# A change to a kernel

A Trainium2 kernel in raw Bass. Each change is traced through the code before it is run; then its result is given, and at the end why.

## The inputs

From the reference program:

~~~python
D_MODEL = 1024
BATCH = 1
SEQ = 512
DEPTH = 1
MEM_LEN = 256
FOX_HEADS = 8
FOX_HEAD_DIM = 64
DSA_HEADS = 8
DSA_HEAD_DIM = 64
IDX_HEADS = 8
IDX_DIM = 64
MEM_HEADS = 4
MEM_HEAD_DIM = 128
BRANCH_WIDTH = 512
N_BRANCHES = 3
D_FF = 2816
ROPE_THETA = 10000.0
Q_BLOCK = 128
TOPK_MAX = 256
EPS = 1e-6
SPLIT_SIZES = (
    BRANCH_WIDTH, BRANCH_WIDTH, BRANCH_WIDTH,
    FOX_HEADS,
    BRANCH_WIDTH, DSA_HEAD_DIM, DSA_HEAD_DIM,
    IDX_HEADS * IDX_DIM, IDX_DIM, IDX_HEADS,
    BRANCH_WIDTH,
    N_BRANCHES * D_MODEL,
)
SPLIT_POINTS = tuple(int(v) for v in np.cumsum(SPLIT_SIZES)[:-1])
D_IN = int(sum(SPLIT_SIZES))
D_MIX = D_MODEL
C_CONV = D_MIX // 2
C_POOL = D_MIX - C_CONV
CONV_HEADS = 8
CONV_WIDTH = 31
POOL_WINDOWS = (2, 4, 8, 16)
N_POOL_GROUPS = len(POOL_WINDOWS)
POOL_GROUP = C_POOL // N_POOL_GROUPS
D_IN_2 = 2 * C_CONV + C_POOL
D_FF_2 = ((8 * D_MODEL // 3 + 255) // 256) * 256
RMS_EPS = 1e-6
LN_EPS = 1e-5
_drawn_inputs = setup_inputs
def setup_inputs(seed=0):
    out = dict(first_inputs(seed))
    for name, value in second_inputs(seed + 1).items():
        if name != "x":
            out[name + "_2"] = value
    return out
def setup_inputs(seed=0):
    import zlib
    import numpy as np
    out = dict(_drawn_inputs(seed))
    spreads = {}
    factors = {'ffn1_norm': 4.72,
     'mix_norm': 4.511,
     'mem_norm': 8.0,
     'fox_q_norm': 8.0,
     'fox_k_norm': 8.0,
     'dsa_q_norm': 8.0,
     'dsa_k_norm': 8.0,
     'mem_q_norm': 8.0,
     'mem_k_norm': 8.0,
     'ffn2_norm': 6.614,
     'b_in_2': 38.186,
     'b_dw_2': 20.163,
     'ln_g_2': 84.683,
     'ln_b_2': 200.0,
     'g_mix_2': 8.0,
     's_pool_2': 8.0,
     'g_ffn_2': 8.0}
    for name, (base, spread) in spreads.items():
        noise = np.random.default_rng([zlib.crc32(name.encode()), seed]).standard_normal(out[name].shape)
        drawn = base * np.exp(spread * noise) if base else spread * noise
        out[name] = __import__('jax').numpy.asarray(drawn.astype(out[name].dtype))
    for name, factor in factors.items():
        out[name] = (out[name] * factor).astype(out[name].dtype)
    return out
~~~

## The kernel

This version passes the check below. Parts that the changes do not touch are left out, as marked.

~~~python
from contextlib import ExitStack
import numpy as np
import concourse.bass as bass
from concourse import mybir
ALU = mybir.AluOpType
ACT = mybir.ActivationFunctionType
F32 = mybir.dt.float32
F32R = mybir.dt.float32r
I32 = mybir.dt.int32
P = 128
D = 1024
S = 512
MEM = 256
DK = D // P
# ... lines 15 to 17 left out
HD = 64
MHEADS = 4
FF = 2816
FC = FF // P
QB = S // P
# ... lines 23 to 34 left out
RAW = 4
SPL = 2
IN_STEPS = (["ik"] + ["iq"] * 4 + ["fq"] * 4 + ["fk"] * 3 + ["fk", "km"] + ["fv", "km"] * 2 + ["fv", "km"]
            + ["fv", "vm"] + ["dk", "vm"] + ["dq", "vm"] * 2 + ["dq"] * 2 + ["mq"] * 4)
GATES = 3 * DK
N_GU, N_DN, N_IN, N_BR, N_WO, N_IN2, N_WO2 = 2 * FC, FC, len(IN_STEPS) + GATES, 12, 8, 12, 8
U_GU1 = 0
U_DN1 = U_GU1 + N_GU
U_IN = U_DN1 + N_DN
U_BR = U_IN + N_IN
U_WO = U_BR + N_BR
U_GU2 = U_WO + N_WO
U_DN2 = U_GU2 + N_GU
U_IN2 = U_DN2 + N_DN
U_WO2 = U_IN2 + N_IN2
U_GU3 = U_WO2 + N_WO2
U_DN3 = U_GU3 + N_GU
UNITS = U_DN3 + N_DN
# ... lines 53 to 61 left out
ITEMS = ([("idx", h, q, (q + 1) * P) for q in range(1, QB) for h in range(HEADS)]
# ... lines 63 to 79 left out
def build(nc, T):
    ctx = ExitStack()
    with ctx:
        base = [16512]
        def at(name, shape, dt, offset=None):
            size = int(np.prod(shape[1:])) * 4
            if offset is None:
                offset = base[0]
                base[0] += size + (-size) % 32
            return nc.alloc_sbuf_tensor_at(name, shape, dt, offset=offset)
        raw = at("raw_weights", [P, RAW, DK * P], F32)
        wh = at("weights_high", [P, SPL, DK * P], F32R)
        wl = at("weights_low", [P, SPL, DK * P], F32R)
# ... lines 93 to 96 left out
        big = base[0]
# ... lines 98 to 100 left out
        K2 = S * 4
# ... lines 102 to 111 left out
        tri = at("triangle", [P, S], F32, big + 26 * K2 + 1024)
# ... lines 113 to 128 left out
        wpool = at("pool_weights", [P, 4, P], F32, big + 32 * K2)
        vec = at("vectors", [P, NV], F32)
        ident = at("identity", [P, P], F32)
        ones = at("ones", [P, P], F32)
        bd = at("ones_by_head", [P, P], F32)
# ... lines 134 to 138 left out
        km = at("mem_k", [P, 4, MEM], F32)
        vm = at("mem_v", [P, MEM // P, BW], F32)
        iw = at("idx_weights", [P, QB, HEADS], F32)
        eps = at("epsilons", [P, 4], F32)
        forget = at("log_forget", [P, 2, QB, HEADS], F32)
# ... lines 144 to 150 stand in the diff
        def v(name, c=0):
            o = VEC_COLS[name][0] + c
            return vec[:, o:o + 1]
# ... lines 154 to 157 left out
                return gates_late[:, g - 15, :]
            return gates_last[:, g - 19, :] if g < 23 else gates_end[:, 0, :]
        mem_in = at("mem_in", [P, DK, MEM], F32, big + 29 * K2)
# ... lines 161 to 166 stand in the diff
        sel_at = [None, 0, 2 * P, 5 * P]
        bank = [ctx.enter_context(nc.psum_tensor(f"bank{i}", [P, S], F32)) for i in range(8)]
        sems = {}
        def sem(name):
            if name not in sems:
                sems[name] = ctx.enter_context(nc.semaphore(name))
            return sems[name]
        raw_loaded = [sem(f"raw_loaded{i}") for i in range(RAW)]
        high_done, low_done, unit_done = sem("high_done"), sem("low_done"), sem("unit_done")
        t_in, sq_in, rope_t = [tiles[i] for i in (0, 1, 2, 5)], tiles[3:5], tiles[7]
        soft, probs_t, fbias, cum = tiles[2:5], tiles[5:7], tiles[0:2], tiles[8]
        proj = [bank[0], bank[1], bank[7]]
        NORM = ("fq", "fk", "dk", "dq", "mq", "km")
        ROPE = ("iq", "ik", "dq", "dk")
        TURN = ("fv", "vm", "ik", "dk")
        INPUTS = ("ffn1", "mix", "ffn2", "mix2", "ffn3", "final")
        NORMS = ("ffn1", "mix", "mem", "ffn2", "mix2", "ln", "ffn3", "final")
        def fed(name, m):
# ... lines 185 to 190 stand in the diff
            return sum(k in kinds for k in steps[:j + 1])
        def chunk_of(steps, j):
            return steps[:j].count(steps[j])
        def tokens(kind):
            return MEM if kind in ("km", "vm") else S
        def heads(kind):
            return 1 if kind in ("mq", "km") else 2
        def chunk_id(n):
            kind, hd = ITEMS[n][:2]
            return {"fox": hd // 2, "dsa": 4 + hd // 2, "mem": 8 + hd}[kind]
# ... lines 201 to 205 left out
            return (och[:, c - 8, :], ocl[:, c - 8, :]) if c >= 8 else (xh[:, c, :], xl[:, c, :])
        SPLIT0 = max(GATE_STEP[-1] + 2, len(ITEMS) - 4)
# ... lines 208 to 214 stand in the diff
        def gates_at(n):
            return [g for g in range(GATES) if max(GATE_STEP[g] + 1, 0) == n]
        block = ctx.enter_context(nc.Block())
        @block.sync
        def _(sp):
            sp.dma_start(vec[:, :], T["vectors"]).then_inc(sem("vectors_loaded"), 16)
            for c in range(4):
                sp.dma_start(h[:, 2 * c:2 * c + 2, :], T["x_t"][:, 2 * c:2 * c + 2, :]).then_inc(sem(f"x_loaded{c}"), 16)
                if c < 2:
                    sp.dma_start(raw[:, c, :], T["weights"][c]).then_inc(raw_loaded[c], 16)
            for dst, src in ((ident, "identity"), (ones, "ones"), (bd, "ones_by_head"),
                             (rot, "rotate_halves"), (cmask, "causal_mask")):
                sp.dma_start(dst[:, :], T[src]).then_inc(sem("constants_loaded"), 16)
            for u in range(2, RAW):
                sp.dma_start(raw[:, u, :], T["weights"][u]).then_inc(raw_loaded[u], 16)
            sp.dma_start(pos[:, :], T["positions"]).then_inc(sem("positions_loaded"), 16)
            with sp.Fori(1, UNITS // RAW) as i:
                for s in range(RAW):
                    sp.wait_ge(low_done, i * RAW + (s - RAW + 1))
                    sp.dma_start(raw[:, s, :], T["weights"][bass.ds(i * RAW + s, 1)].rearrange("a p n -> p (a n)")
                                 ).then_inc(raw_loaded[s], 16)
            for m in range(DK):
                sp.wait_ge(sem("out_ready"), m + 1)
                sp.dma_start(T["out_t"][:, m, :], out_t[:, m, :]).then_inc(sem("out_stored"), 16)
# ... lines 239 to 249 stand in the diff
                w = slice(k * P, (k + 1) * P)
                pe.matmul(out, wh[:, u % SPL, w], rh, start=start, stop=False)
                pe.matmul(out, wl[:, u % SPL, w], rh, start=False, stop=False)
                return pe.matmul(out, wh[:, u % SPL, w], rl, start=False, stop=stop)
            def project(u, out, rh, rl, low_at, n=S):
                pe.wait_ge(low_done, low_at)
                for k in range(DK):
                    mm = products(out, u, k, rh[:, k, 0:n], rl[:, k, 0:n], k == 0, k == DK - 1)
                mm.then_inc(unit_done, 1)
            def spread_unit(name, u, rh, rl, low_at, first=False, last=False):
                pe.wait_ge(low_done, low_at)
# ... lines 261 to 264 left out
                mm.then_inc(unit_done, 1)
            def pair_start(name, u0, out0, out1):
                for k in range(DK + 3):
                    for unit, out, c in ((u0, out0, k), (u0 + 1, out1, k - 3)):
                        if not 0 <= c < DK:
                            continue
                        if c == 0:
                            pe.wait_ge(low_done, unit + 1)
                        if unit == u0:
                            pe.wait_ge(sem("input_low"), fed(name, c))
                            if c == 0 and name != "ffn1":
                                pe.wait_ge(sem("residual_added"), added(name, 1))
                        mm = products(out, unit, c, xh[:, c, :], xl[:, c, :], c == 0, c == DK - 1)
                        if c == DK - 1:
# ... lines 279 to 289 stand in the diff
                for b in range(QB):
                    mm = pe.matmul(bank[5][:, b * P:(b + 1) * P], root[:, 1, b:b + 1].to_broadcast([P, P]),
                                   ident[:, :], start=True, stop=True)
                mm.then_inc(sem("norm_spread"), 1)
            def gate_up(name, feed, u0):
                pair_start(feed, u0, bank[0][:, :], bank[1][:, :])
                project(u0 + 2, bank[2][:, :], xh, xl, u0 + 3)
                spread_factor(feed)
                project(u0 + 3, bank[3][:, :], xh, xl, u0 + 4)
                with pe.Fori(1, FC // 2) as i:
# ... lines 300 to 303 left out
            def down(name, feed, u0):
                pe.wait_ge(sem(f"{feed}_factor"), 1)
                pe.wait_ge(sem(f"{name}_banks"), FC)
                pe.wait_ge(sem(f"{name}_split"), FC)
                for f in range(2):
                    spread_unit(name, u0 + f, hh[:, f, :], hl[:, f, :], u0 + f + 1, first=(f == 0))
                with pe.Fori(0, (FC - 6) // 4) as i:
                    for c in range(4):
                        f = bass.ds(i * 4 + (c + 2), 1)
                        spread_unit(name, u0 + 2 + c, hh[:, f, :].rearrange("p a n -> p (a n)"),
                                    hl[:, f, :].rearrange("p a n -> p (a n)"), i * 4 + (u0 + c + 3))
                pe.wait_ge(sem(f"{name}_split"), FC + 1)
                for f in range(FC - 4, FC):
                    spread_unit(name, u0 + f, hh[:, f, :], hl[:, f, :], u0 + f + 1, last=(f == FC - 1))
            def stepped(fill):
                n_steps = len(IN_STEPS)
                for j in range(2, n_steps + FLUSH):
# ... lines 321 to 330 left out
                    else:
                        fill(FILLS[j - n_steps])
                    if j == 2:
                        spread_factor("mix")
                    for i in ((0, 1) if j == 2 else (j - 1,)):
                        if i >= n_steps:
                            continue
                        kind, n = IN_STEPS[i], tokens(IN_STEPS[i])
                        if kind in NORM:
                            k = upto_step(IN_STEPS, NORM, i)
# ... lines 341 to 353 stand in the diff
                            if k > 2:
                                pe.wait_ge(sem("in_turned_out"), k - 2)
                            lo = HD if kind in ("ik", "dk") else 0
                            for b in range(n // P):
# ... lines 358 to 379 stand in the diff
                        k = upto_step(IN_STEPS, ROPE, i)
                        pe.wait_ge(sem("in_taken"), i + 1)
                        if kind in NORM:
                            pe.wait_ge(sem("in_normed"), upto_step(IN_STEPS, NORM, i))
                        if k > 1:
                            pe.wait_ge(sem("in_roped"), k - 1)
                        m = HD if kind in ("dk", "ik") else P
                        pe.matmul(bank[3][0:m, :], rot[0:m, 0:m], t_in[i % 4][0:m, :], start=True, stop=True
                                  ).then_inc(sem("in_rotated"), 1)
                    if j == 4:
                        pe.wait_ge(sem("forget_logs"), 1)
                        pe.wait_ge(sem("triangle_loaded"), 16)
                        for b in range(QB):
                            mm = pe.matmul(bank[6][0:HEADS, b * P:S], forget[:, 0, b, :], tri[:, 0:S - b * P],
                                           start=(b == 0), stop=(b == QB - 1))
# ... lines 395 to 411 stand in the diff
                        mm.then_inc(sem("norm_spread"), 1)
            pe.wait_ge(sem("constants_loaded"), 16 * 5)
            gate_up("g1", "ffn1", U_GU1)
            down("g1", "ffn1", U_DN1)
            def gate_products():
                for g in range(GATES):
# ... lines 418 to 420 left out
                    for k in range(DK):
                        for part in range(3):
                            if k == 0 and part == 0:
                                pe.wait_ge(low_done, u + 1)
# ... lines 425 to 430 left out
                            if k == DK - 1 and part == 2:
                                mm.then_inc(unit_done, 1)
# ... lines 433 to 438 left out
            def scores(n):
                kind, hd, q, ext = ITEMS[n]
# ... lines 441 to 457 left out
            def fox_bias(hd):
                if hd:
                    pe.wait_ge(sem("bias_out"), hd)
                pe.matmul(bank[2][:, :], ident[0:HEADS, hd:hd + 1].to_broadcast([HEADS, P]), cum[0:HEADS, :],
                          start=True, stop=True).then_inc(sem("bias"), 1)
# ... lines 463 to 471 left out
            def weigh(n):
                kind, hd, q, ext = ITEMS[n]
# ... lines 474 to 485 left out
            pe.wait_ge(sem("in_normed"), upto_step(IN_STEPS, NORM, 99))
            pe.wait_ge(sem("in_roped"), upto_step(IN_STEPS, ROPE, 99))
            pe.wait_ge(sem("in_turned_out"), upto_step(IN_STEPS, TURN, 99))
            pe.wait_ge(sem("shared_keys"), 32)
            for n in range(len(ITEMS) + WEIGH_LAG):
                if n < len(ITEMS):
                    kind, hd, q, _ = ITEMS[n]
# ... lines 493 to 510 left out
            for m in range(DK):
                for n in range(3):
                    if n == 0 and m >= 2:
                        pe.wait_ge(sem("branches_read"), m - 1)
                    for k in range(BK):
                        b = (m * 3 + n) * BK + k
                        if b % DK == 0:
                            pe.wait_ge(low_done, U_BR + b // DK + 1)
# ... lines 519 to 523 left out
                        if b % DK == DK - 1:
                            mm.then_inc(unit_done, 1)
# ... lines 526 to 542 left out
            pe.wait_ge(sem("pool_weights_loaded"), 16)
# ... lines 544 to 571 left out
            pe.wait_ge(sem("residual_added"), added("final", 4))
            sums("final")
            pe.wait_ge(sem("residual_added"), added("final", 5))
            spread_factor("final")
        @block.scalar
        def _(act):
            def high(u, i=None):
                wait, trip = (lambda c: c) if i is None else (lambda c: i * 4 + c), u // RAW + 1
                act.wait_ge(raw_loaded[u % RAW], 16 * trip if i is None else i * 16 + 16 * trip)
                if u >= SPL or i is not None:
                    act.wait_ge(unit_done, wait(u - SPL + 1))
                act.copy(wh[:, u % SPL, :], raw[:, u % RAW, :]).then_inc(high_done, 1)
            def after(u, i=None):
                if u + SPL < UNITS:
                    high(u + SPL, i=i)
            def feed_chunk(name, gain, m):
                if gain:
                    act.activation(xh[:, m, :], h[:, m, :], ACT.Copy, scale=v(gain, m)).then_inc(sem("input_high"), 1)
                act.activation(tiles[m][:, :], h[:, m, :], ACT.Square).then_inc(sem("input_square"), 1)
            def feed_root(name, src, n=QB, count=D, bias=0):
# ... lines 592 to 599 stand in the diff
                n_steps = len(IN_STEPS)
                for j in range(n_steps + 1):
                    if j < n_steps:
                        after(U_IN + j)
                        if j == 0:
                            feed_root("mix", bank[4])
                        kind, n = IN_STEPS[j], tokens(IN_STEPS[j])
                        if kind in NORM:
                            k = upto_step(IN_STEPS, NORM, j)
                            act.wait_ge(sem("in_taken"), j + 1)
                            if k > 2:
                                act.wait_ge(sem("in_summed"), k - 2)
                            act.activation(sq_in[k % 2][:, 0:n], t_in[j % 4][:, 0:n], ACT.Square
                                           ).then_inc(sem("in_squared"), 1)
# ... lines 614 to 625 stand in the diff
                        act.wait_ge(sem("act_own"), 2)
                        act.activation(forget[:, 1], forget[:, 1], ACT.Exp, scale=-1.0).then_inc(sem("act_own"), 1)
                        act.wait_ge(sem("act_own"), 3)
                        act.activation(forget[:, 1], forget[:, 1], ACT.Ln, bias=eps[:, 3:4]
                                       ).then_inc(sem("forget_ln"), 1)
                    m = j - MEM_STEP
                    if 0 <= m < DK:
                        act.wait_ge(sem("mem_loaded"), 16)
                        act.activation(mem_h[:, m, :], mem_in[:, m, :], ACT.Copy, scale=v("mem_norm", m)
                                       ).then_inc(sem("mem_high"), 1)
                    if 0 <= m - 1 < DK:
# ... lines 637 to 644 stand in the diff
                            act.dma_start(t[HD:P, :], t[0:HD, :]).then_inc(sem("shared_keys"), 16)
            def gate_up(name, feed_name, u0):
                def pair(i):
                    for c in range(2):
                        after(u0 + 2 * c, i)
                        if c == 0 and i is None:
                            feed_root(feed_name, bank[4])
                            after(u0 + 1)
                        one = (0 if i is None else i * 2) + (c + 1)
                        act.wait_ge(sem(f"{name}_gate"), one)
                        act.activation(tiles[c][:, :], tiles[c][:, :], ACT.Silu).then_inc(sem(f"{name}_silu"), 1)
                        if c or i is not None:
                            after(u0 + 2 * c + 1, i)
                        act.wait_ge(sem(f"{name}_act"), one)
                        f = bass.ds(i * 2 + c, 1) if i is not None else slice(c, c + 1)
                        act.copy(hh[:, f, :].rearrange("p a n -> p (a n)"), tiles[2 + c][:, :]
                                 ).then_inc(sem(f"{name}_high"), 1)
# ... lines 662 to 672 stand in the diff
                if m % 2 == 0:
                    act.wait_ge(sem(f"x_loaded{m // 2}"), 16)
                feed_chunk("ffn1", "ffn1_norm", m)
# ... lines 676 to 678 left out
            act.wait_ge(sem("angles"), 1)
            act.activation(turns[:, :], ang[:, :], ACT.Abs).then_inc(sem("act_own"), 1)
            act.activation(sin[:, :], ang[:, :], ACT.Sin).then_inc(sem("sine"), 1)
# ... lines 682 to 692 stand in the diff
                    after(gate_unit(g))
                if n < N_IDX:
# ... lines 695 to 700 left out
                elif n < len(ITEMS):
                    ext, c = ITEMS[n][3], n % 4
                    act.wait_ge(sem("shifted"), n - N_IDX + 1)
                    act.activation(soft[n % 3][:, 0:ext], soft[n % 3][:, 0:ext], ACT.Exp, scale=-1.0,
                                   bias=stat[:, 0, c:c + 1], accum_out=stat[:, 1, c:c + 1]).then_inc(sem("exped"), 1)
# ... lines 706 to 712 left out
                for c in SPLITS.get(n, ()):
                    act.wait_ge(sem("heads_out"), c + 1)
                    act.wait_ge(unit_done, U_BR)
# ... lines 716 to 725 left out
            for u in range(U_BR, U_BR + N_BR):
                after(u)
                for m in range(DK):
                    if U_BR + (12 * m + 11) // DK == u:
                        act.wait_ge(sem("merge_summed"), m + 1)
# ... lines 731 to 744 stand in the diff
                    feed_root("mix2", bank[4])
                c = chunk_of(IN2_STEPS, j)
                if kind == "s":
                    act.wait_ge(sem("in2_taken"), j + 1)
                    act.activation(sig[:, c % 2, :], sig[:, c % 2, :], ACT.Sigmoid, bias=v("b_in_2", 4 + c)
                                   ).then_inc(sem("glu_sigmoid"), 1)
                if kind == "p":
                    act.wait_ge(sem("in2_taken"), j + 1)
                    act.activation(pool_in[:, c, PADW:], pool_in[:, c, PADW:], ACT.Identity, bias=v("b_in_2", 8 + c)
# ... lines 754 to 760 left out
            for c in range(4):
                act.wait_ge(sem("centred"), c + 1)
                act.activation(tiles[2 + c][:, :], conv[:, c, :], ACT.Square).then_inc(sem("ln_square"), 1)
            feed_root("ln", bank[7], count=4 * P, bias=1)
            for c in range(4):
                act.wait_ge(sem("ln_scaled"), c + 1)
# ... lines 767 to 778 stand in the diff
            owned = [0]
            def own(ins):
# ... lines 781 to 783 left out
            def low(name, gain, m):
                dve.wait_ge(sem("input_high"), fed(name, m))
                dve.scalar_tensor_tensor(out=xl[:, m, :], in0=h[:, m, :], scalar=v(gain, m),
                                         in1=xh[:, m, :].bitcast(F32), op0=ALU.mult, op1=ALU.subtract
                                         ).then_inc(sem("input_low"), 1)
            def inverse(name, n=QB):
                dve.wait_ge(sem("norm_root"), nth(name))
                dve.reciprocal(root[:, 1, 0:n], root[:, 0, 0:n]).then_inc(sem("norm_inverse"), 1)
# ... lines 792 to 796 left out
            def feed(name, gain, gathered, u_last, share, parts=True):
                for m in range(DK):
                    if m < DK - 1:
                        dve.wait_ge(sem(f"{gathered}_gathered"), m + 1)
                    else:
                        dve.wait_ge(unit_done, u_last + 1)
                    dve.scalar_tensor_tensor(out=h[:, m, :], in0=bank[m][:, :], scalar=share,
                                             in1=h[:, m, :], op0=ALU.mult, op1=ALU.add
                                             ).then_inc(sem("residual_added"), 1)
                    if parts and m:
                        low(name, gain, m - 1)
                if parts:
                    low(name, gain, DK - 1)
            def gate_up(name, u0):
                dve.sem_inc(sem(f"{name}_split"), 1)
                with dve.Fori(0, FC // 2) as i:
                    for c in range(2):
                        one = i * 2 + (c + 1)
                        dve.wait_ge(unit_done, i * 4 + (u0 + 2 * c + 1))
                        dve.tensor_tensor(tiles[c][:, :], bank[2 * c][:, :], rstd[:, :], ALU.mult
                                          ).then_inc(sem(f"{name}_gate"), 1)
                        dve.wait_ge(unit_done, i * 4 + (u0 + 2 * c + 2))
# ... lines 819 to 830 left out
            def stepped():
                n_steps = len(IN_STEPS)
                for j in range(n_steps + FLUSH):
                    if j < n_steps:
                        n = tokens(IN_STEPS[j])
                        i = j - 4
                        if i >= 0:
                            for kinds, name in ((TURN, "turned"), (NORM, "normed"), (ROPE, "roped")):
                                if IN_STEPS[i] in kinds:
                                    dve.wait_ge(sem(f"in_{name}"), upto_step(IN_STEPS, kinds, i))
                        dve.wait_ge(unit_done, U_IN + j + 1)
                        dve.tensor_tensor(t_in[j % 4][:, 0:n], proj[j % 3][:, 0:n],
# ... lines 843 to 855 stand in the diff
                        dve.wait_ge(sem("in_turned"), k)
                        src = bank[4 + k % 2][:, 0:n].rearrange("p (b f) -> p b f", f=P)
                        if kind in ("fv", "vm"):
                            dst = fv if kind == "fv" else vm
                            dve.tensor_copy(dst[:, :, c * P:(c + 1) * P], src).then_inc(sem("in_turned_out"), 1)
                        elif kind == "dk":
                            dve.tensor_copy(dv[:, :, :], src[:, :, 0:HD]).then_inc(sem("in_turned_out"), 1)
                        else:
                            for b in range(QB):
# ... lines 865 to 867 left out
                            dve.tensor_scalar(iw[:, :, :], src[:, :, HEADS:2 * HEADS],
                                              HEADS ** -0.5 * HD ** -0.5, None, ALU.mult
                                              ).then_inc(sem("in_turned_out"), 1)
                    i = j - 2
                    if 0 <= i < n_steps and IN_STEPS[i] in NORM:
                        kind, n, c = IN_STEPS[i], tokens(IN_STEPS[i]), chunk_of(IN_STEPS, i)
                        m = HD if kind == "dk" else P
                        t = t_in[i % 4][0:m, 0:n]
# ... lines 876 to 884 stand in the diff
                        m = HD if kind in ("dk", "ik") else P
                        t = t_in[i % 4][0:m, :]
                        out = {"iq": iq[:, c, :], "dq": dq[:, c, :], "ik": ki[0:HD, :], "dk": kd[0:HD, :]}[kind]
                        dve.wait_ge(sem("in_rotated"), k)
                        if k > 1:
                            dve.wait_ge(sem("in_roped"), k - 1)
# ... lines 891 to 896 stand in the diff
                                                 in0=forget[:, 0].rearrange("p b h -> p (b h)"), scalar=0.0,
                                                 in1=forget[:, 1].rearrange("p b h -> p (b h)"),
                                                 op0=ALU.min, op1=ALU.subtract).then_inc(sem("forget_logs"), 1)
# ... lines 900 to 902 left out
                    m = j - MEM_STEP
                    if 0 <= m < DK:
                        dve.wait_ge(sem("mem_high"), m + 1)
# ... lines 906 to 912 stand in the diff
                        dve.wait_ge(sem("mem_factor"), 1)
            for c, val in enumerate((EPS, LN_EPS, float(np.pi / 2), 1.0)):
                dve.memset(eps[:, c:c + 1], val).then_inc(sem("eps_set"), 1)
            dve.wait_ge(sem("vectors_loaded"), 16)
            for name, scale in (("fox_q_norm", HD ** -0.5), ("dsa_q_norm", HD ** -0.5), ("mem_q_norm", P ** -0.5)):
                own(dve.tensor_scalar(v(name), v(name), scale, None, ALU.mult))
            dve.wait_ge(sem("positions_loaded"), 16)
            own(dve.tensor_copy(turns[:, :], pos[:, :]))
            own(dve.tensor_scalar(ang[:, :], turns[:, :], v("inv_freq"), None, ALU.mult))
# ... lines 922 to 936 left out
            def bias(hd):
                dve.wait_ge(sem("bias"), hd + 1)
# ... lines 939 to 948 left out
            def shift(n):
                kind, hd, q, ext = ITEMS[n]
                s, c = n - N_IDX, n % 4
                if kind == "fox":
                    add = fbias[hd % 2][:, 0:ext]
                    dve.wait_ge(sem("bias_out"), hd + 1)
                elif kind == "dsa":
                    add = kept(q) if q else cmask[:, S - P:S]
                else:
                    add = cmask[:, 0:ext]
# ... lines 959 to 961 left out
                dve.tensor_tensor_reduce(soft[n % 3][:, 0:ext], bank[3 + n % 2][:, 0:ext], add, -1.0, 3.0e38,
                                         ALU.add, ALU.min, stat[:, 0, c:c + 1]).then_inc(sem("shifted"), 1)
            def normalise(n):
# ... lines 965 to 967 left out
                dve.tensor_scalar(soft[n % 3][:, 0:ext], soft[n % 3][:, 0:ext], stat[:, 2, c:c + 1], None,
                                  ALU.mult).then_inc(sem("probs"), 1)
            dve.wait_ge(sem("in_roped"), upto_step(IN_STEPS, ROPE, 99))
            dve.wait_ge(sem("in_normed"), upto_step(IN_STEPS, NORM, 99))
            dve.wait_ge(sem("in_turned_out"), upto_step(IN_STEPS, TURN, 99))
            pending = []
            for n in range(LAST + 1):
                if N_IDX <= n - 1 < len(ITEMS):
                    normalise(n - 1)
                if n < len(ITEMS):
                    kind, hd, q, ext = ITEMS[n]
# ... lines 979 to 982 left out
                    if kind == "idx":
                        dve.wait_ge(sem("relu_done"), n + 1)
                        dve.scalar_tensor_tensor(out=kept(q), in0=soft[n % 3][:, 0:ext], scalar=iw[:, q, hd:hd + 1],
                                                 in1=kept(q) if hd else cmask[:, S - ext:S],
                                                 op0=ALU.mult, op1=ALU.add).then_inc(sem("idx_added"), 1)
# ... lines 988 to 990 left out
                for g in gates_at(n):
                    dve.wait_ge(unit_done, gate_unit(g) + 1)
# ... lines 993 to 1010 left out
            for m in range(DK):
                dve.wait_ge(sem("gate_ready"), 3 * (m + 1))
                if m % 2:
                    dve.wait_ge(unit_done, U_BR + (12 * m + 11) // DK + 1)
# ... lines 1015 to 1037 left out
            def taps():
                for c in range(4):
                    for k in range(TAPS):
                        w = v("w_dw_2", c * TAPS + k)
                        src = glu[:, c, k:k + S]
# ... lines 1043 to 1047 left out
                        else:
                            dve.scalar_tensor_tensor(out=conv[:, c, :], in0=src, scalar=w, in1=conv[:, c, :],
                                                     op0=ALU.mult, op1=ALU.add).then_inc(sem("conv_done"), 1)
# ... lines 1051 to 1053 left out
            for j, kind in enumerate(IN2_STEPS):
                c = chunk_of(IN2_STEPS, j)
                out = {"a": tiles[c % 2][:, :], "s": sig[:, c % 2, :], "p": pool_in[:, c, PADW:]}[kind]
                dve.wait_ge(unit_done, U_IN2 + j + 1)
                dve.tensor_tensor(out, proj[j % 3][:, :], rstd[:, :], ALU.mult).then_inc(sem("in2_taken"), 1)
# ... lines 1059 to 1067 left out
            for g, width in enumerate(WINDOWS):
# ... lines 1069 to 1071 left out
                src, shift_by, k = pool_in[:, g, :], 1, 0
                while shift_by < width:
                    dst = (psum_a, psum_b)[k % 2]
                    own(dve.tensor_tensor(dst[:, PADW:], src[:, PADW:], src[:, PADW - shift_by:PADW - shift_by + S],
                                          ALU.add))
                    src, shift_by, k = dst, shift_by * 2, k + 1
# ... lines 1078 to 1161 left out
def constants():
    i = np.arange(P)
    ident = np.eye(P, dtype=np.float32)
    by_head = (i[:, None] // HD == i[None, :] // HD).astype(np.float32)
    rot = np.zeros((P, P), np.float32)
    for m in range(P):
        first = m % HD < HD // 2
# ... lines 1169 to 1171 left out
    tri = np.ones((P, S), np.float32)
# ... lines 1173 to 1175 left out
def kernel(**inputs):
# ... lines 1177 to 1196 left out
    T = {n: nc.dram_tensor(n, x.shape, mybir.dt.from_np(x.dtype), kind="ExternalInput").ap()
         for n, x in arrays.items()}
    T["out_t"] = nc.dram_tensor("out_t", (P, DK, S), F32, kind="ExternalOutput").ap()
# ... lines 1200 to 1203 left out
~~~

## The check

Each version is built for the chip and then run in the instruction-level simulator with its race detector on. The run must end, and the outputs must be finite and agree with the reference within bounds. A version can fail by a data race, a semaphore race, a deadlock, NaN or inf, wrong values, a read of memory that it has not written, or a refusal by the build. The simulator fills memory that was never written with NaN and refuses most reads of bytes that still belong to an earlier tile. The race detector takes semaphore waits and drains, with what follows from them, as order. Queue order serves between TensorE's matmuls and transposes, except in the row-tile case below; on another engine it does not order a compute instruction's write after an earlier compute instruction's read, whatever the distance. It also counts as data races, when nothing orders them, two engines on one PSUM bank and 32-partition quadrant, reads included; two matmuls from different row tiles of one tiling mode into one bank and quadrant; and two Pool instructions in which different Q7 cores both read or both write the same 16 partitions, the cores being counted from each operand's start partition. A wait on an engine's compute instruction covers its earlier compute instructions. Most reads of SBUF or PSUM bytes last written under another tensor's name are refused, padding included.

## Change 1, to the kernel above

~~~diff
--- before.py
+++ after.py
@@ -144,7 +144,6 @@
         mx8 = at("top8", [P, 8], F32)
         stat = at("softmax_stats", [P, 3, 4], F32)
         root = at("token_root", [P, 2, QB], F32)
-        hroot = at("head_root", [P, 2, 2, 2 * QB], F32)
         t_at = base[0]
         tiles = [at(f"tile{i}", [P, S], F32) for i in range(9)]
         assert base[0] <= 229368, base[0]
@@ -161,6 +160,7 @@
         mem_h = at("mem_high", [P, DK, MEM], F32R, big + 33 * K2)
         mem_l = at("mem_low", [P, DK, MEM], F32R, big + 37 * K2)
         mem_rstd = at("mem_token_factor", [P, MEM], F32, big + 41 * K2)
+        head_root = [at(f"head_root{i}", [P, S], F32, big + (42 + i) * K2) for i in range(2)]
         pos = at("positions_in", [P, S], I32, big + 15 * K2)
         ang, turns, turns_raw = (at(f"angle{i}", [P, S], F32, big + (16 + i) * K2) for i in range(3))
         out_t = at("out_t", [P, DK, S], F32, x_at)
@@ -185,6 +185,8 @@
             return INPUTS.index(name) * DK + m + 1
         def added(name, m):
             return fed(name, m) - DK
+        def squares(name, m):
+            return (INPUTS.index(name) + (name not in ("ffn1", "mix"))) * (DK - 1) + m
         def nth(name):
             return NORMS.index(name) + 1
         def upto_step(steps, kinds, j):
@@ -208,7 +210,7 @@
         SPLITS = {SPLIT0: (0, 1), SPLIT0 + 1: (2, 3), SPLIT0 + 2: (4, 5), SPLIT0 + 3: (6, 7), SPLIT0 + 4: (8,),
                   SPLIT0 + 5: (9,), SPLIT0 + 6: (10,), SPLIT0 + 7: (11,)}
         LAST = SPLIT0 + 8
-        MEM_STEP = 1
+        MEM_STEP = 0
         SEARCH0 = HEADS
         def gate_unit(g):
             return U_IN + len(IN_STEPS) + g
@@ -239,11 +241,49 @@
             sp.wait_ge(sem("out_stored"), 16 * DK)
         @block.gpsimd
         def _(pool):
-            with pool.Fori(0, UNITS // RAW) as i:
-                for s in range(RAW):
-                    pool.wait_ge(high_done, i * RAW + (s + 1))
-                    pool.tensor_tensor(wl[:, s % SPL, :], raw[:, s, :], wh[:, s % SPL, :].bitcast(F32),
-                                       ALU.subtract).then_inc(low_done, 1)
+            def low_part(u, i=None):
+                pool.wait_ge(high_done, u + 1 if i is None else i * RAW + (u + 1))
+                pool.tensor_tensor(wl[:, u % SPL, :], raw[:, u % RAW, :], wh[:, u % SPL, :].bitcast(F32),
+                                   ALU.subtract).then_inc(low_done, 1)
+            def low_parts(first, end):
+                start, stop = -(-first // RAW), end // RAW
+                for u in range(first, start * RAW):
+                    low_part(u)
+                with pool.Fori(start, stop) as i:
+                    for s in range(RAW):
+                        low_part(s, i)
+                for u in range(stop * RAW, end):
+                    low_part(u)
+            added_up = [0]
+            def add_square(total, square):
+                pool.tensor_tensor(total, total, square, ALU.add).then_inc(sem("squares_added"), 1)
+                added_up[0] += 1
+                pool.wait_ge(sem("squares_added"), added_up[0])
+            def add_squares(name):
+                for m in range(1, DK):
+                    pool.wait_ge(sem("input_square"), fed(name, m))
+                    add_square(tiles[0][:, :], tiles[m][:, :])
+            low_part(0)
+            low_part(1)
+            add_squares("ffn1")
+            low_parts(2, U_IN + 2)
+            add_squares("mix")
+            for j in range(2, len(IN_STEPS)):
+                low_part(U_IN + j)
+                m = j - MEM_STEP - 4
+                if 1 <= m < DK:
+                    pool.wait_ge(sem("mem_square"), m + 1)
+                    add_square(mem_in[:, 0, :], mem_in[:, m, :])
+                if m == DK:
+                    break
+            low_parts(U_IN + j + 1, U_GU2 + 2)
+            add_squares("ffn2")
+            low_parts(U_GU2 + 2, U_IN2 + 2)
+            add_squares("mix2")
+            low_parts(U_IN2 + 2, U_GU3 + 2)
+            add_squares("ffn3")
+            low_parts(U_GU3 + 2, UNITS)
+            add_squares("final")
         @block.tensor
         def _(pe):
             def products(out, u, k, rh, rl, start, stop):
@@ -279,11 +319,10 @@
                             mm.then_inc(unit_done, 1)
                 sums(name)
             def sums(name):
-                for m in range(DK):
-                    pe.wait_ge(sem("input_square"), fed(name, m))
-                    for b in range(QB):
-                        mm = pe.matmul(bank[4][:, b:b + 1], tiles[m][:, b * P:(b + 1) * P], ones[:, 0:1],
-                                       start=(m == 0 and b == 0), stop=(m == DK - 1), skip_group_check=True)
+                pe.wait_ge(sem("squares_added"), squares(name, DK - 1))
+                for b in range(QB):
+                    mm = pe.matmul(bank[4][:, b:b + 1], tiles[0][:, b * P:(b + 1) * P], ones[:, 0:1],
+                                   start=True, stop=True)
                 mm.then_inc(sem("norm_sum"), 1)
             def spread_factor(name):
                 pe.wait_ge(sem("norm_inverse"), nth(name))
@@ -341,13 +380,10 @@
                             pe.wait_ge(sem("in_squared"), k)
                             if k > 1:
                                 pe.wait_ge(sem("in_rooted"), k - 1)
-                            if j == MEM_STEP + 10:
+                            if j == MEM_STEP + 12:
                                 pe.wait_ge(sem("norm_root"), nth("mem"))
-                            nh = heads(kind)
-                            for b in range(n // P):
-                                mm = pe.matmul(bank[2][:, b * nh:(b + 1) * nh], sq_in[k % 2][:, b * P:(b + 1) * P],
-                                               bd[:, 0:P:HD] if nh == 2 else ones[:, 0:1], start=True, stop=True)
-                            mm.then_inc(sem("in_summed"), 1)
+                            pe.matmul(bank[2][:, 0:n], (bd if heads(kind) == 2 else ones)[:, :],
+                                      sq_in[k % 2][:, 0:n], start=True, stop=True).then_inc(sem("in_summed"), 1)
                         if kind in TURN:
                             k = upto_step(IN_STEPS, TURN, i)
                             pe.wait_ge(sem("in_taken"), i + 1)
@@ -358,22 +394,6 @@
                                 mm = pe.transpose(bank[4 + k % 2][:, b * P:b * P + P - lo],
                                                   t_in[i % 4][lo:P, b * P:(b + 1) * P], ident[lo:P, lo:P])
                             mm.then_inc(sem("in_turned"), 1)
-                    i = j - 2
-                    if i < n_steps and IN_STEPS[i] in NORM:
-                        kind, n = IN_STEPS[i], tokens(IN_STEPS[i])
-                        k, nh = upto_step(IN_STEPS, NORM, i), heads(kind)
-                        if j == MEM_STEP + 11:
-                            pe.wait_ge(sem("mem_factor"), 1)
-                        pe.wait_ge(sem("in_inverse"), k)
-                        if k > 1:
-                            pe.wait_ge(sem("in_normed"), k - 1)
-                        for b in range(n // P):
-                            for hd in range(nh):
-                                m = P // nh
-                                mm = pe.matmul(bank[6][hd * m:(hd + 1) * m, b * P:(b + 1) * P],
-                                               hroot[:, 1, k % 2, b * nh + hd:b * nh + hd + 1].to_broadcast([P, m]),
-                                               ident[:, :], start=True, stop=True)
-                        mm.then_inc(sem("in_spread"), 1)
                     i = j - 3
                     if i >= 0 and IN_STEPS[i] in ROPE:
                         kind = IN_STEPS[i]
@@ -395,17 +415,15 @@
                         mm.then_inc(sem("forget_summed"), 1)
                     if j == 6:
                         pe.wait_ge(sem("forget_out"), 1)
-                    if j == MEM_STEP + 9:
-                        pe.wait_ge(sem("mem_square"), DK)
+                    if j == MEM_STEP + 11:
+                        pe.wait_ge(sem("squares_added"), squares("mix", DK - 1) + DK - 1)
                         pe.wait_ge(sem("in_rooted"), upto_step(IN_STEPS, NORM, j - 1))
-                        for m in range(DK):
-                            for b in range(MEM // P):
-                                mm = pe.matmul(bank[2][:, 8 + b:9 + b], mem_in[:, m, b * P:(b + 1) * P], ones[:, 0:1],
-                                               start=(m == 0 and b == 0), stop=(m == DK - 1), skip_group_check=True)
+                        for b in range(MEM // P):
+                            mm = pe.matmul(bank[2][:, b:b + 1], mem_in[:, 0, b * P:(b + 1) * P], ones[:, 0:1],
+                                           start=True, stop=True)
                         mm.then_inc(sem("norm_sum"), 1)
-                    if j == MEM_STEP + 10:
+                    if j == MEM_STEP + 12:
                         pe.wait_ge(sem("norm_inverse"), nth("mem"))
-                        pe.wait_ge(sem("in_normed"), upto_step(IN_STEPS, NORM, j - 2))
                         for b in range(MEM // P):
                             mm = pe.matmul(bank[6][:, b * P:(b + 1) * P], root[:, 1, b:b + 1].to_broadcast([P, P]),
                                            ident[:, :], start=True, stop=True)
@@ -592,8 +610,10 @@
                 act.wait_ge(sem("norm_sum"), nth(name))
                 act.activation(root[:, 0, 0:n], src[:, 0:n], ACT.Sqrt, bias=eps[:, bias:bias + 1], scale=1.0 / count
                                ).then_inc(sem("norm_root"), 1)
-            def feed(name, gain):
+            def feed(name, gain, u_last):
                 for m in range(DK):
+                    if m == 3:
+                        after(u_last)
                     act.wait_ge(sem("residual_added"), added(name, m))
                     feed_chunk(name, gain, m)
             def stepped():
@@ -614,12 +634,12 @@
                     i = j - 1
                     if i >= 0 and IN_STEPS[i] in NORM:
                         kind, n = IN_STEPS[i], tokens(IN_STEPS[i])
-                        k, nh = upto_step(IN_STEPS, NORM, i), heads(kind)
+                        k = upto_step(IN_STEPS, NORM, i)
                         act.wait_ge(sem("in_summed"), k)
                         if k > 2:
-                            act.wait_ge(sem("in_inverse"), k - 2)
-                        act.activation(hroot[:, 0, k % 2, 0:nh * n // P], bank[2][:, 0:nh * n // P], ACT.Sqrt,
-                                       bias=eps[:, 0:1], scale=float(nh) / P).then_inc(sem("in_rooted"), 1)
+                            act.wait_ge(sem("in_normed"), k - 2)
+                        act.activation(head_root[k % 2][:, 0:n], bank[2][:, 0:n], ACT.Sqrt, bias=eps[:, 0:1],
+                                       scale=float(heads(kind)) / P).then_inc(sem("in_rooted"), 1)
                     if j == 2:
                         act.wait_ge(sem("forget_in"), 1)
                         act.activation(forget[:, 1], forget[:, 0], ACT.Abs).then_inc(sem("act_own"), 1)
@@ -637,8 +657,8 @@
                         act.wait_ge(sem("mem_low"), m)
                         act.activation(mem_in[:, m - 1, :], mem_in[:, m - 1, :], ACT.Square
                                        ).then_inc(sem("mem_square"), 1)
-                    if m == 9:
-                        feed_root("mem", bank[2][:, 8:10], MEM // P)
+                    if m == 11:
+                        feed_root("mem", bank[2], MEM // P)
                     for t, step in ((ki, 0), (kd, IN_STEPS.index("dk"))):
                         if j == step + 4:
                             act.wait_ge(sem("in_roped"), upto_step(IN_STEPS, ROPE, step))
@@ -662,11 +682,13 @@
                 pair(None)
                 with act.Fori(1, FC // 2) as i:
                     pair(i)
-            def down(u0):
+            def down(u0, loads=()):
                 with act.Fori(0, FC // 4) as i:
                     for c in range(4):
                         after(u0 + c, i)
-                for f in range(FC // 4 * 4, FC):
+                for dst, src, name in loads:
+                    act.dma_start(dst, T[src]).then_inc(sem(name), 16)
+                for f in range(FC // 4 * 4, FC - 1):
                     after(u0 + f)
             act.wait_ge(sem("vectors_loaded"), 16)
             for m in range(DK):
@@ -682,11 +704,8 @@
             act.wait_ge(sem("act_own"), 1)
             act.activation(cos[:, :], turns[:, :], ACT.Sin, bias=eps[:, 2:3], scale=-1.0).then_inc(sem("sine"), 1)
             gate_up("g1", "ffn1", U_GU1)
-            down(U_DN1)
-            act.wait_ge(unit_done, U_IN)
-            act.dma_start(tri[:, :], T["triangle"]).then_inc(sem("triangle_loaded"), 16)
-            act.dma_start(mem_in[:, :, :], T["mem_t"]).then_inc(sem("mem_loaded"), 16)
-            feed("mix", "mix_norm")
+            down(U_DN1, ((mem_in[:, :, :], "mem_t", "mem_loaded"), (tri[:, :], "triangle", "triangle_loaded")))
+            feed("mix", "mix_norm", U_IN - 1)
             stepped()
             for n in range(LAST):
                 for g in gates_at(n):
@@ -731,14 +750,12 @@
                         act.copy(mgh[:, m, :], tiles[3 + m % 2][:, :]).then_inc(sem("merged_high"), 1)
                         if m + 2 < DK:
                             sigmoids(m + 2)
-            for u in range(U_WO, U_WO + N_WO):
+            for u in range(U_WO, U_GU2 - 1):
                 after(u)
-            feed("ffn2", "ffn2_norm")
+            feed("ffn2", "ffn2_norm", U_GU2 - 1)
             gate_up("g2", "ffn2", U_GU2)
-            down(U_DN2)
-            act.wait_ge(unit_done, U_IN2)
-            act.dma_start(wpool[:, :, :], T["pool_weights"]).then_inc(sem("pool_weights_loaded"), 16)
-            feed("mix2", "g_mix_2")
+            down(U_DN2, ((wpool[:, :, :], "pool_weights", "pool_weights_loaded"),))
+            feed("mix2", "g_mix_2", U_IN2 - 1)
             for j, kind in enumerate(IN2_STEPS):
                 after(U_IN2 + j)
                 if j == 0:
@@ -767,12 +784,12 @@
                 act.activation(ymix[:, c, :], ymix[:, c, :], ACT.Silu, bias=v("ln_b_2", c)).then_inc(sem("ln_out"), 1)
                 act.wait_ge(sem("ln_out"), c + 1)
                 act.copy(xh[:, c, :], ymix[:, c, :]).then_inc(sem("mixed_high"), 1)
-            for u in range(U_WO2, U_WO2 + N_WO2):
+            for u in range(U_WO2, U_GU3 - 1):
                 after(u)
-            feed("ffn3", "g_ffn_2")
+            feed("ffn3", "g_ffn_2", U_GU3 - 1)
             gate_up("g3", "ffn3", U_GU3)
             down(U_DN3)
-            feed("final", None)
+            feed("final", None, UNITS - 1)
             feed_root("final", bank[4])
         @block.vector
         def _(dve):
@@ -843,13 +860,6 @@
                                           (mem_rstd if n == MEM else rstd)[:, 0:n], ALU.mult
                                           ).then_inc(sem("in_taken"), 1)
                     i = j - 1
-                    if 0 <= i < n_steps and IN_STEPS[i] in NORM:
-                        k = upto_step(IN_STEPS, NORM, i)
-                        w = heads(IN_STEPS[i]) * tokens(IN_STEPS[i]) // P
-                        dve.wait_ge(sem("in_rooted"), k)
-                        if k > 2:
-                            dve.wait_ge(sem("in_spread"), k - 2)
-                        dve.reciprocal(hroot[:, 1, k % 2, 0:w], hroot[:, 0, k % 2, 0:w]).then_inc(sem("in_inverse"), 1)
                     if 0 <= i < n_steps and IN_STEPS[i] in TURN:
                         kind, n, c = IN_STEPS[i], tokens(IN_STEPS[i]), chunk_of(IN_STEPS, i)
                         k = upto_step(IN_STEPS, TURN, i)
@@ -876,9 +886,11 @@
                         out = {"fq": fq, "fk": fk, "mq": mq, "km": km}[kind][:, c, :] if kind[0] != "d" else t
                         gain = ({"f": "fox_", "d": "dsa_", "m": "mem_", "k": "mem_"}[kind[0]]
                                 + ("k" if kind == "km" else kind[1]) + "_norm")
-                        dve.wait_ge(sem("in_spread"), upto_step(IN_STEPS, NORM, i))
-                        dve.scalar_tensor_tensor(out=out, in0=t, scalar=v(gain)[0:m], in1=bank[6][0:m, 0:n],
-                                                 op0=ALU.mult, op1=ALU.mult).then_inc(sem("in_normed"), 1)
+                        k = upto_step(IN_STEPS, NORM, i)
+                        dve.wait_ge(sem("in_inverse"), k)
+                        dve.scalar_tensor_tensor(out=out, in0=t, scalar=v(gain)[0:m],
+                                                 in1=head_root[k % 2][0:m, 0:n], op0=ALU.mult, op1=ALU.mult
+                                                 ).then_inc(sem("in_normed"), 1)
                     i = j - 3
                     if i >= 0 and IN_STEPS[i] in ROPE:
                         k, kind, c = upto_step(IN_STEPS, ROPE, i), IN_STEPS[i], chunk_of(IN_STEPS, i)
@@ -891,6 +903,12 @@
                         dve.tensor_tensor(rope_t[0:m, :], bank[3][0:m, :], sin[0:m, :], ALU.mult)
                         own(dve.tensor_tensor(t, t, cos[0:m, :], ALU.mult))
                         dve.tensor_tensor(out, t, rope_t[0:m, :], ALU.add).then_inc(sem("in_roped"), 1)
+                    i = j - 1
+                    if 0 <= i < n_steps and IN_STEPS[i] in NORM:
+                        k, n = upto_step(IN_STEPS, NORM, i), tokens(IN_STEPS[i])
+                        dve.wait_ge(sem("in_rooted"), k)
+                        root_k = head_root[k % 2][:, 0:n]
+                        dve.reciprocal(root_k, root_k).then_inc(sem("in_inverse"), 1)
                     if j == 2:
                         dve.wait_ge(sem("forget_ln"), 1)
                         dve.scalar_tensor_tensor(out=forget[:, 0].rearrange("p b h -> p (b h)"),
@@ -906,7 +924,7 @@
                         dve.scalar_tensor_tensor(out=mem_l[:, m, :], in0=mem_in[:, m, :], scalar=v("mem_norm", m),
                                                  in1=mem_h[:, m, :].bitcast(F32), op0=ALU.mult, op1=ALU.subtract
                                                  ).then_inc(sem("mem_low"), 1)
-                    if m == 10:
+                    if m == 12:
                         inverse("mem", MEM // P)
                         dve.wait_ge(sem("norm_spread"), nth("mem"))
                         dve.tensor_copy(mem_rstd[:, :], bank[6][:, 0:MEM]).then_inc(sem("mem_factor"), 1)
~~~

### Trace

1. The diff, in order.
- `hroot` is dropped. `head_root` is two [P, S] F32 tiles at big + 42·K2 and big + 43·K2.
- `squares(name, m)` is a new count. `MEM_STEP` goes from 1 to 0.
- Pool: one Fori becomes `low_part`, `low_parts` and `add_squares`, with semaphore `squares_added`.
- PE: `sums` reads `tiles[0]` alone. `in_summed` becomes one [P, n] matmul into bank 2. The `in_spread` block (bank 6) goes. The memory sum moves to step 11 and the memory spread to step 12.
- ACT: `feed` takes `u_last` and runs its last `after` at m == 3. Roots go to `head_root`. `down` issues loads early, and two `unit_done` waits go.
- DVE: the reciprocal is in place on `head_root` and comes after rope. The norm reads SBUF. The memory factor moves to step 12.

2. Placement. K2 is 2048 bytes. `mem_rstd` takes 1024 bytes at 41·K2, so it stays clear of 42·K2. The `hh`/`hl` declarations are left out; 22 chunks of one K2 each would fill 44·K2, ending where `head_root1` ends. Under that layout `head_root` covers hl chunks 20 and 21. Its first write follows `in_summed` 1, which PE raises after every down unit, so those reads are over. Tenants of 42 and 43 in the omitted lines cannot be checked. ACT writes [0:n] before DVE reads [0:n], under the same name.

3. Do Pool's units cover everything once, in order? N_GU = 44, N_DN = 22 and N_IN = 34 + 24 = 58, so U_IN = 66, U_BR = 124, U_GU2 = 144, U_IN2 = 210, U_GU3 = 230, UNITS = 296.
- Units 0 and 1, then `low_parts(2, 68)`: 2, 3, and trips 1..16 (units 4..67).
- The step loop: 68..78, breaking at j = 12 where m = 8.
- `low_parts(79, 146)`: 79, trips 20..35 (80..143), then 144 and 145.
- (146, 212): 146, 147, trips 37..52. (212, 232): trips 53..57. (232, 296): trips 58..73.

Every unit occurs once. The wait `i * RAW + (u + 1)` equals the unit plus one, and slots u % 2 and u % 4 match ACT's.

4. Does `squares` agree with Pool's count? ffn1 ends at 7 and mix at 14. The memory adds take m = 1..7, reaching 21. ffn2 gives 3·7 + 7 = 28, mix2 35, ffn3 42, final 49. PE's memory wait is 14 + 7 = 21. All agree. Each add is followed by `pool.wait_ge(sem("squares_added"), added_up[0])`, so accumulation through `total` is ordered. The operands are SBUF fp32 on full partitions, and Pool touches no PSUM.

5. Could a tile be overwritten before Pool reads it? `fed(name, 1)` covers the squares of chunks 0 and 1, since ACT's wait covers earlier ones. The next writers, DVE's `tiles[c]` or `t_in`, use `rstd`, whose spread follows norm_inverse, norm_root, norm_sum and `squares_added`. ACT passes `norm_sum` in `feed_root` before its next tile writes. Closed.

6. Can Pool's square waits deadlock the weights? For mix, units 66 and 67 have their low parts before `add_squares("mix")`. `pair_start` needs only those two, and PE then stops in `sums`. High part 67 comes at feed m == 3: `after(65)` waits `unit_done` 66. Chunks 0..2 need residuals 1..3. DVE's printed wait for these is a gathered count, not `unit_done`; the raising lines are omitted, but the last down unit's weights (unit 65) were converted by `after(63)`, so nothing needs high 67. For final, `u + SPL < UNITS` is false and nothing is queued.

7. Does the earlier feed overwrite operands still being read? The sharp case is ffn3: WO2 reads `xh`, and feed writes xh[0..2] with only `after(U_GU3 - 2)` passed, that is `unit_done` ≥ 229. One WO2 unit may be running. Its chunk order is omitted. If the last unit reads chunk 3 or 7, writes 0..2 miss it, and xh[3] follows the wait for 230. DVE's `low` follows `input_high`, so xl has the same protection. A last chunk of 0..2 would race; no printed line shows that.

8. Early loads. The last loop call, i = 4, c = 3, runs `high(u0 + 5, 4)` and waits `unit_done` ≥ u0 + 20, so hl chunks 0..19 are consumed. With hl at 22·K2, mem_in (29..33) covers chunks 7..10, the triangle (26.5..27.5) covers 4 and 5, and wpool covers 10. All are finished before the DMA is issued.

9. Memory schedule. ACT copies chunk j at step j and squares chunk j-1 after `mem_low` j, from DVE step j-1. Pool at j adds m = j-4, squared at ACT step j-3, behind a high part issued at step j-2. No cycle results. At PE step 11 `in_summed` for step 10 comes first, then `in_rooted` through step 10, then bank 2 columns 0..1. ACT step 11 reads them. PE's next bank 2 write is step 12, where IN_STEPS[11] is fk, so the NORM branch does run `wait_ge(norm_root, 3)`. The data is kept until read.

10. PE step 12 waits `norm_inverse` 3 from the end of DVE step 12. DVE first needs unit 78, its own earlier reciprocal, and `in_rooted` for step 11. That needs `in_summed` for step 11, issued earlier in PE step 12. DVE then waits `norm_spread` 3, which PE can raise. km first occurs at step 13, after `mem_factor`. Bank 6 held forget sums, released by `forget_out` at step 6. Later PE writers follow km's `in_squared`, hence DVE's `in_taken` after the copy; the removed bank 6 wait is not missed.

11. Head norms. `bd` or `ones` as stationary gives each partition its head's sum, scaled by 2/128 or 1/128. One 512-column fp32 output fills one bank, within the Trainium skill's PSUM limit. For dk, rows 0..63 use head 0. PE overwrites bank 2 only after `in_rooted` k-1. ACT overwrites `head_root[k % 2]` after `in_normed` k-2, raised by DVE step j-1 at the latest.

12. DVE writes the reciprocal exactly over its input, not shifted; the VectorE page's overlap warning concerns partial overlap. The norm waits `in_inverse` k, so the same-engine read is fenced. `t` and `head_root` both start at partition 0, avoiding the quadrant hazard. Rope at step j waits for `in_rotated`, which PE issues without needing the moved reciprocal of step j-1. The last NORM step, 33, takes its reciprocal at 34 and its norm at 35; these offsets within FLUSH are the old ones.

13. `sums` issues four single matmuls with start and stop. Clearing bits leaves neighbouring columns' data, as the Trainium skill's PSUM page states. PE waits all seven adds, so bank 4's residual read is also over.

14. No fault stands. The riskiest access is feed's early xh write for ffn3, protected at chunk 3 by `if m == 3: after(u_last)` and before that by `unit_done` 229. The residual risk is the omitted WO2 order and omitted tenants of 42..43·K2. The forecast is a pass.

Verdict before the run: it passes the check (chance of passing: 80 in 100).

### Result

The version passed the check.

## Why change 1 passed

A near version read memory that it had not written, or went out of bounds:

~~~text
RuntimeError: Attempt to read data for sbuf tensor mem_token_factor_114 (id: 71) accessed memory that's potentially conflicting with
  - hidden_low_56 (line 89, 
~~~

From that version to this one:

~~~diff
--- before.py
+++ after.py
@@ -211,5 +211,5 @@
                   SPLIT0 + 5: (9,), SPLIT0 + 6: (10,), SPLIT0 + 7: (11,)}
         LAST = SPLIT0 + 8
-        MEM_STEP = 1
+        MEM_STEP = 0
         SEARCH0 = HEADS
         def gate_unit(g):
@@ -683,8 +683,10 @@
                 with act.Fori(1, FC // 2) as i:
                     pair(i)
-            def down(u0):
+            def down(u0, loads=()):
                 with act.Fori(0, FC // 4) as i:
                     for c in range(4):
                         after(u0 + c, i)
+                for dst, src, name in loads:
+                    act.dma_start(dst, T[src]).then_inc(sem(name), 16)
                 for f in range(FC // 4 * 4, FC - 1):
                     after(u0 + f)
@@ -703,8 +705,5 @@
             act.activation(cos[:, :], turns[:, :], ACT.Sin, bias=eps[:, 2:3], scale=-1.0).then_inc(sem("sine"), 1)
             gate_up("g1", "ffn1", U_GU1)
-            down(U_DN1)
-            act.wait_ge(unit_done, U_IN - 1)
-            act.dma_start(tri[:, :], T["triangle"]).then_inc(sem("triangle_loaded"), 16)
-            act.dma_start(mem_in[:, :, :], T["mem_t"]).then_inc(sem("mem_loaded"), 16)
+            down(U_DN1, ((mem_in[:, :, :], "mem_t", "mem_loaded"), (tri[:, :], "triangle", "triangle_loaded")))
             feed("mix", "mix_norm", U_IN - 1)
             stepped()
@@ -756,7 +755,5 @@
             feed("ffn2", "ffn2_norm", U_GU2 - 1)
             gate_up("g2", "ffn2", U_GU2)
-            down(U_DN2)
-            act.wait_ge(unit_done, U_IN2 - 1)
-            act.dma_start(wpool[:, :, :], T["pool_weights"]).then_inc(sem("pool_weights_loaded"), 16)
+            down(U_DN2, ((wpool[:, :, :], "pool_weights", "pool_weights_loaded"),))
             feed("mix2", "g_mix_2", U_IN2 - 1)
             for j, kind in enumerate(IN2_STEPS):
~~~

The place easiest to break is the first read of `mem_rstd`. In `IN_STEPS` the first "km" is index 13: one "ik", four "iq", four "fq", three "fk", then "fk" at 12 and "km" at 13. At the head of DVE step 13, `(mem_rstd if n == MEM else rstd)[:, 0:n]` therefore reads `mem_rstd`.

Its only printed write, `dve.tensor_copy(mem_rstd[:, :], bank[6][:, 0:MEM])`, stands near the end of the step where `m == 12`, with `m = j - MEM_STEP`. With `MEM_STEP = 0` that is step 12, followed by `dve.wait_ge(sem("mem_factor"), 1)`, so the value is in place one step before the read.

In the near version `MEM_STEP = 1` moved the copy to the end of step 13, behind the read in the same step on the same queue. The bytes at `big + 41 * K2` still belonged to the hidden low halves, and the message names exactly this pair: a read of `mem_token_factor` against `hidden_low`. The kernel before the change also had `MEM_STEP = 1`, but copied at `m == 10`, that is step 11.

The deciding rule is the check's: most reads of SBUF or PSUM bytes last written under another tensor's name are refused. The order of steps comes from the code.

On a chip. No chip run of this version is shown, and a pass in the simulator leaves that open.

The trace in hindsight. The forecast was right. Step 10 decided it: "km first occurs at step 13, after `mem_factor`", since the copy now falls in step 12. Step 14 ranked the `xh` write for ffn3 as riskiest, whereas the near run shows the margin lay in the `mem_rstd` schedule, one step wide. Step 2's guess at the `hh`/`hl` layout rested on left-out lines; the message confirms that `hidden_low` overlaps `mem_token_factor`, but not the exact chunk numbers used in steps 2 and 8. Steps 6 and 7 also rested on left-out lines, the gathered increments and the chunk order of the last WO2 unit. The pass settles these doubts, and the one about tenants of 42 and 43·K2, for the simulator only.

To carry over. When a software-pipelined stage is moved by changing its start step and trigger offsets, add them to get the step that writes the shared result, and compare that step, and the place within it, with the first step that reads it.
